# A change to a kernel

A Trainium2 kernel in Tile for eight cores. Each change is traced through the code before it is run; then its result is given, and at the end why.

## The inputs

From the reference program:

~~~python
D_MODEL = 1024
BATCH = 1
SEQ = 1024
DEPTH = 1
PLE_DIM = 256
EPS = 1e-6
S5_WIDTH = D_MODEL
S5_GROUP = 16
S5_GROUPS = S5_WIDTH // S5_GROUP
S5_STATE = 64
DT_MIN = 1e-3
DT_MAX = 1e-1
LRU_WIDTH = D_MODEL
LRU_HEADS = max(4, LRU_WIDTH // 256)
LRU_BLOCK = LRU_WIDTH // LRU_HEADS
CONV_WIDTH = 4
CONV_PAD = (2, 1)
LRU_C = 8.0
FFN_HIDDEN = -(-8 * D_MODEL // (3 * 256)) * 256
IN_COLS = S5_WIDTH + 2 * LRU_WIDTH + 2 * D_MODEL
SPLITS = [S5_WIDTH, S5_WIDTH + LRU_WIDTH, S5_WIDTH + 2 * LRU_WIDTH, S5_WIDTH + 2 * LRU_WIDTH + D_MODEL]
kernel_name = "hybrid_s5_rglru_gated_encoder_block"
_first_inputs = setup_float32
_narrow_inputs = setup_float32
~~~

## The kernel

This version passes the check below. Parts that the changes do not touch are left out, as marked.

~~~python
# ... lines 1 to 19 stand in the diff
        "s5_b_re": (None, None, a, None, None),
        "s5_b_im": (None, None, a, None, None),
        "s5_c_re": (None, None, a, None, None),
        "s5_c_im": (None, None, a, None, None),
        "s5_d": (None, a),
        "lru_conv_w": (None, None, h),
        "lru_conv_b": (None, h),
        "lru_wa": (None, None, h, None, "hbm"),
        "lru_wx": (None, None, h, None, "hbm"),
# ... lines 29 to 32 left out
def kernel(tc, ins, outs):
    nc = tc.nc
    V, S, G, PE, SY = nc.vector, nc.scalar, nc.gpsimd, nc.tensor, nc.sync
# ... lines 36 to 38 left out
    def stream(dst, src, depth=3):
        i = SY.dma_start(out=dst, in_=src)
        if len(chain) >= depth:
            tc.add_manual_dep(i.ins, chain[-depth].ins.name, SYNC, reason="stream depth")
        chain.append(i)
        return i
    def tt(e, o, a, b, op):
        return e.tensor_tensor(out=o, in0=a, in1=b, op=op)
    def mul(e, o, a, b):
        return tt(e, o, a, b, OP.mult)
    def add(e, o, a, b):
        return tt(e, o, a, b, OP.add)
    def sub(e, o, a, b):
        return tt(e, o, a, b, OP.subtract)
    def ts(e, o, a, s1, s2, o0, o1):
        return e.tensor_scalar(out=o, in0=a, scalar1=s1, scalar2=s2, op0=o0, op1=o1)
# ... lines 55 to 69 stand in the diff
        V.memset(mhalf[:], -0.5)
        hpi = keep.tile([128, 1], F32, name="hpi")
        V.memset(hpi[:], TWO_PI / 4)
        send1 = keep.tile([128, 8, 128], BF, name="send1")
        send2 = keep.tile([128, 8, 128], BF, name="send2")
        send3 = keep.tile([128, 8, 2, 128], BF, name="send3")
# ... lines 76 to 78 left out
        pt = keep.tile([128, 256], BF, name="pt")
        gf = keep.tile([128, 1024], BF, name="gf")
        st = keep.tile([128, 8], F32, name="st")
        P2 = keep.tile([128, 48], F32, name="P2")
        cw, cb, gbias, al, sd = P2[:, 0:8], P2[:, 8:10], P2[:, 10:14], P2[:, 14:16], P2[:, 16:17]
        glub32, gffn, gple = P2[:, 17:25], P2[:, 25:33], P2[:, 33:41]
# ... lines 85 to 98 stand in the diff
        ):
            px_cm = tc.sbuf_pool(name="px", bufs=1)
            px = px_cm.__enter__()
            wi = px.tile([128, 8, 768], BF, name="wi")
            uT = px.tile([128, 8, 8, 128], BF, name="uT")
            pr1 = p1.tile([128, 128], BF, name="pr1")
            pr2 = p1.tile([128, 128], BF, name="pr2")
            ldr = p1.tile([128, 2], BF, name="ldr")
            V.memset(pr1[:], 0.0)
            V.memset(pr2[:], 0.0)
            def flat(n):
                return ins[n][0].rearrange("d g p -> (d g p)").rearrange("(q e) -> q e", e=128)
            SY.dma_start(out=pr1[0:8, :], in_=flat("s5_lambda_re"))
            S.dma_start(out=pr1[8:16, :], in_=flat("s5_lambda_im"))
            S.dma_start(out=ldr[32:40, :], in_=ins["s5_log_dt"][0].rearrange("d (a b) -> (d a) b", b=2))
            SY.dma_start(out=pr1[16:24, :], in_=ins["g_mix"][0].rearrange("(k p) -> k p", p=128))
# ... lines 115 to 117 left out
            def bflat(n):
                return ins[n][0].rearrange("d g p h -> (d g) p h").rearrange("(q b) p h -> (b p) q h", b=2)
            S.dma_start(out=bre[:], in_=bflat("s5_b_re"))
            S.dma_start(out=bim[:], in_=bflat("s5_b_im"))
            w_in = wview("w_in")
            def load_wi(dst, src0, n):
                SY.dma_start(out=wi[:, :, dst : dst + n], in_=w_in[:, :, bass.ds(src0, n)])
            load_wi(0, pid * 128, 128)
            for ri, n in enumerate(("s5_c_re", "s5_c_im")):
                S.dma_start(out=cn[:, ri], in_=ins[n][0].rearrange("d g h p -> (g h) d p"))
            load_wi(128, (pid - pid % 2) * 128 + 1024, 256)
            wga = p1.tile([128, 2, 2, 2, 128], BF, name="wga")
            row = 0
            for n, v in (
# ... lines 132 to 134 left out
                ("lru_bx", lambda t: t[0]),
                ("lru_a_logit", lambda t: t[0]),
                ("s5_d", lambda t: t[:, :]),
                ("s5_glu_b", lambda t: t[0].rearrange("(k p) -> k p", p=128)),
                ("g_ffn", lambda t: t[0].rearrange("(k p) -> k p", p=128)),
# ... lines 140 to 149 stand in the diff
            for j in range(3):
# ... lines 151 to 174 stand in the diff
                    repeat="R p f -> S p R f",
                )
                cc.wait_inc(rv, 16, acquire=[uT[:]])
                gather = cc.last_trigger
            first = []
            for t, n in ((w_glu, "s5_glu_w"), (w_ao, "w_a_out"), (w_bo, "w_b_out"), (w_o[:], "w_o")):
                v = wview(n)
                for k in range(0, 8, 2):
                    i = stream(t[:, k : k + 2, :], v[:, k : k + 2, :])
                    if len(first) < 3:
# ... lines 185 to 200 stand in the diff
            f8 = p1.tile([128, 8], F32, name="f8")
            t8 = p1.tile([128, 8], F32, name="t8")
            r8 = p1.tile([128, 8], F32, name="r8")
            kk = p1.tile([128, 128], F32, name="kk")
            G.iota(kk[:], [[1, 128]], base=0, channel_multiplier=0, allow_small_or_imprecise_dtypes=True)
            S.activation(dt[:], ldt, AF.Exp)
            mul(V, zr[:], lre, dt[:])
            V.scalar_tensor_tensor(out=f0[:], in0=lim, scalar=INV_2PI, in1=dt[:], op0=OP.mult, op1=OP.mult)
            frac(V, f0[:], f0[:], t8[:])
            ts(V, f8[:], f0[:], 8.0, None, OP.mult, OP.bypass)
            frac(V, f8[:], f8[:], t8[:])
            S.activation(r8[:], zr[:], AF.Exp, scale=8.0)
# ... lines 213 to 217 left out
            kb = kk[:, None, 0:9].to_broadcast([128, 8, 9])
            mul(V, mag[:], zr[:, :, None].to_broadcast([128, 8, 9]), kb)
            S.activation(mag[:], mag[:], AF.Exp)
            mul(V, an[:], f0[:, :, None].to_broadcast([128, 8, 9]), kb)
            frac(V, an[:], an[:], tn[:])
            S.activation(pwi[:], an[:], AF.Sin, scale=TWO_PI)
            S.activation(an[:], an[:], AF.Abs)
            S.activation(pwr[:], an[:], AF.Sin, scale=-TWO_PI, bias=hpi[:])
# ... lines 226 to 231 left out
            mul(
                G,
                big1[:],
                f8[:, :, None].to_broadcast([128, 8, 128]),
                kk[:, None, :].to_broadcast([128, 8, 128]),
            )
            frac(V, big1[:], big1[:], big2[:])
            S.activation(sinT[:], big1[:], AF.Sin, scale=TWO_PI)
            S.activation(big1[:], big1[:], AF.Abs)
            S.activation(cosT[:], big1[:], AF.Sin, scale=-TWO_PI, bias=hpi[:])
            rT = p1.tile([128, 8, 128], F32, name="rT")
            S.copy(rT[:], r8[:, :, None].to_broadcast([128, 8, 128]))
            G.memset(rT[:, :, 0:1], 0.0)
            den = p1.tile([128, 8], F32, name="den")
            wr = p1.tile([128, 8], F32, name="wr")
            wim = p1.tile([128, 8], F32, name="wim")
            nr = p1.tile([128, 8], F32, name="nr")
            mul(V, den[:], lre, lre)
            mul(V, t8[:], lim, lim)
            add(V, den[:], den[:], t8[:])
            V.reciprocal(out=den[:], in_=den[:])
            ts(V, nr[:], pwr[:, :, 1], -1.0, None, OP.add, OP.bypass)
            ni = pwi[:, :, 1]
            mul(V, wr[:], nr[:], lre)
            mul(V, t8[:], ni, lim)
            add(V, wr[:], wr[:], t8[:])
            mul(V, wr[:], wr[:], den[:])
            mul(V, wim[:], ni, lre)
            mul(V, t8[:], nr[:], lim)
            sub(V, wim[:], wim[:], t8[:])
# ... lines 262 to 265 left out
            wrb = wr[:, :, None].to_broadcast([128, 8, 16])
            wib = wim[:, :, None].to_broadcast([128, 8, 16])
            mul(V, bbr[:], bre[:], wrb)
            mul(V, tb[:], bim[:], wib)
            sub(V, bbr[:], bbr[:], tb[:])
            mul(V, bbi[:], bim[:], wrb)
            mul(V, tb[:], bre[:], wib)
            add(V, bbi[:], bbi[:], tb[:])
            pbr = p1.tile([128, 8, 8], F32, name="pbr")
            pbi = p1.tile([128, 8, 8], F32, name="pbi")
            for o, i in ((pbr, pwr), (pbi, pwi)):
                V.tensor_copy(o[:, 0:4, :], i[:, 0:4, 7::-1])
# ... lines 278 to 298 stand in the diff
                for b in range(2):
# ... lines 300 to 366 stand in the diff
                for k in range(8):
                    PE.matmul(
                        m[:],
                        lhsT=wi[:, k, col : col + 128],
                        rhs=uT[:, half * 4 : half * 4 + 4, k, :],
                        start=(k == 0),
                        stop=(k == 7),
                    )
                return m
            for half in range(2):
                m = ps.tile([128, 512], F32, name="mm", tag="mm", bufs=4)
                for s4 in range(4):
                    s = half * 4 + s4
                    for k in range(8):
                        PE.matmul(
# ... lines 382 to 384 left out
                            start=(k == 0),
                            stop=(k == 7),
                        )
                V.tensor_copy(
                    ua[:, :, half * 4 : half * 4 + 4, :],
# ... lines 390 to 406 stand in the diff
                vr = ps.tile([128, 4, 128], F32, name="vr", tag="vr", bufs=1)
                vi = ps.tile([128, 4, 128], F32, name="vi", tag="vi", bufs=1)
                for a in range(4):
                    for b in range(2):
                        rhs = U[:, 2 * a + b, :] if d == 0 else U[:, 2 * a + b, ::-1]
                        for ri, v in ((0, vr), (1, vi)):
                            PE.matmul(
                                v[b * 64 : b * 64 + 64, a, :],
                                lhsT=bT[:, ri, d * 4 + a, b * 64 : b * 64 + 64],
                                rhs=rhs,
# ... lines 417 to 422 stand in the diff
                mul(V, m[0][:], vr[:], cs)
                mul(V, m[1][:], vi[:], sn)
                mul(V, m[2][:], vi[:], cs)
                mul(V, m[3][:], vr[:], sn)
                add(V, m[0][:], m[0][:], m[1][:])
                sub(V, m[2][:], m[2][:], m[3][:])
                z = [p1.tile([128, 4, 128], BF, name=f"z{i}", tag=f"z{i}", bufs=1) for i in range(2)]
                rr = rT[:, d * 4 : d * 4 + 4, :].rearrange("p a c -> p (a c)")
                for zz, ww in ((z[0], m[0]), (z[1], m[2])):
                    V.tensor_tensor_scan(
# ... lines 433 to 436 left out
                        op0=OP.mult,
                        op1=OP.add,
                    )
                m = [p1.tile([128, 4, 128], BF, name=f"rot{i}", tag=f"rot{i}", bufs=1) for i in range(4)]
                mul(V, m[0][:], z[0][:], cs)
                mul(V, m[1][:], z[1][:], sn)
                mul(V, m[2][:], z[1][:], cs)
                mul(V, m[3][:], z[0][:], sn)
                for ri, (x0, x1, op) in enumerate(((m[0], m[1], OP.subtract), (m[2], m[3], OP.add))):
                    if d == 0:
# ... lines 447 to 452 stand in the diff
                    V.tensor_scalar_mul(dg[:, t, j, :], ident[:], cw[:, t * 2 + j : t * 2 + j + 1])
            na = p1.tile([128, 2], F32, name="na")
            sc = p1.tile([128, 2], F32, name="sc")
            sc2 = p1.tile([128, 2], F32, name="sc2")
            hb = p1.tile([128, 4], F32, name="hb")
            ts(V, hb[:], gbias, 0.5, None, OP.mult, OP.bypass)
            ts(V, na[:], al, -1.0, None, OP.mult, OP.bypass)
            tt(V, na[:], na[:], al, OP.min)
            S.activation(sc[:], na[:], AF.Exp)
            S.activation(sc[:], sc[:], AF.Ln, bias=1.0)
            ts(V, na[:], al, -1.0, 0.0, OP.mult, OP.max)
            add(V, sc[:], sc[:], na[:])
            ts(V, sc2[:], sc[:], -8.0, None, OP.mult, OP.bypass)
            ts(V, sc[:], sc[:], -4.0, None, OP.mult, OP.bypass)
            xc = p1.tile([128, 2, 1024], BF, name="xc")
            for j in range(2):
                for b in range(2):
                    m = ps.tile([128, 512], F32, name="mm", tag="mm", bufs=4)
                    for t in range(4):
                        PE.matmul(
                            m[:],
                            lhsT=dg[:, t, j, :],
                            rhs=xb[:, j, b * 512 + t : b * 512 + t + 512],
                            start=(t == 0),
                            stop=(t == 3),
                        )
                    S.activation(xc[:, j, b * 512 : b * 512 + 512], m[:], AF.Identity, bias=cb[:, j : j + 1])
            xo = p1.tile([128, 1024], BF, name="xo")
# ... lines 481 to 489 stand in the diff
                            PE.matmul(
                                m[:],
                                lhsT=wga[:, gi, d, k, :],
                                rhs=xc[:, k, b * 512 : b * 512 + 512],
# ... lines 494 to 496 left out
                        S.activation(
                            (r_[d] if gi == 0 else i_[d])[:, b * 512 : b * 512 + 512],
                            m[:],
                            AF.Tanh,
# ... lines 501 to 546 stand in the diff
                V.tensor_tensor_scan(
                    out=hh[:, d, ::sl],
                    data0=a_[d][:, ::sl],
                    data1=vv_[:, d, ::sl],
                    initial=0.0,
# ... lines 552 to 567 stand in the diff
        with tc.collective(replica_groups=ALL, shared_outs=[recv1[:], recv2[:], recv3[:]], sems=3) as cc:
            r1, r2, r3 = cc.sems
            cc.remote_dma_broadcast_einops(recv2[:], send2[:], remote_sem=r2, rearrange="R P S F -> S P R F")
            cc.wait_inc(r2, 16, acquire=[recv2[:]])
            cc.remote_dma_broadcast_einops(
                recv3[:].rearrange("p r a f -> p r (a f)"),
                send3[:].rearrange("p r a f -> p r (a f)"),
                remote_sem=r3,
                rearrange="R P S F -> S P R F",
            )
            cc.wait_inc(r3, 16, acquire=[recv3[:]])
            cc.remote_dma_broadcast_einops(recv1[:], send1[:], remote_sem=r1, rearrange="R P S F -> S P R F")
            cc.wait_inc(r1, 16, acquire=[recv1[:]])
        with (
# ... lines 582 to 598 stand in the diff
                            lhsT=w[:, k, (m0 + i) * 128 : (m0 + i + 1) * 128],
                            rhs=rhs(k),
                            start=(k == 0),
                            stop=(k == 7),
                        )
                return acc
            for h in range(2):
                acc = wstat(w_glu, lambda k: recv2[:, k, :], h * 4)
                for i in range(4):
                    S.activation(
                        sg[:, h * 4 + i, :], acc[:, i, :], AF.Sigmoid, bias=glub32[:, h * 4 + i : h * 4 + i + 1]
                    )
                mul(V, ya[:, h * 4 : h * 4 + 4, :], sg[:, h * 4 : h * 4 + 4, :], recv2[:, h * 4 : h * 4 + 4, :])
            mg = p2.tile([128, 8, 128], BF, name="mg")
            mb = p2.tile([128, 8, 128], BF, name="mb", tag="sg")
            for h in range(2):
                acc = wstat(w_ao, lambda k: ya[:, k, :], h * 4)
                sl = slice(h * 4, h * 4 + 4)
                mul(V, mg[:, sl, :], acc[:], recv3[:, sl, 0, :])
            for h in range(2):
                acc = wstat(w_bo, lambda k: recv1[:, k, :], h * 4)
                sl = slice(h * 4, h * 4 + 4)
# ... lines 621 to 631 stand in the diff
                for k in range(8):
                    PE.matmul(
# ... lines 634 to 643 stand in the diff
                vv = p2.tile([128, 1024], BF, name=name + "n", tag="vn")
                V.tensor_scalar_mul(vv[:], h[:], r)
                tp = ps.tile([128, 8, 128], BF, name="tp2", tag="tp2", bufs=1)
                for k in range(8):
                    PE.transpose(tp[:, k, :], vv[:, k * 128 : k * 128 + 128], ident[:])
                vT = p2.tile([128, 8, 128], BF, name=name + "T", tag="vT")
                for h_ in range(2):
                    sl = slice(h_ * 4, h_ * 4 + 4)
                    mul(V, vT[:, sl, :], tp[:, sl, :], g[:, sl, None].to_broadcast([128, 4, 128]))
                return vT
            tp = ps.tile([128, 8, 128], BF, name="tp2", tag="tp2", bufs=1)
            for k in range(2):
                PE.transpose(tp[:, k, :], pt[:, k * 128 : k * 128 + 128], ident[:])
# ... lines 657 to 691 stand in the diff
                for k in range(2):
                    PE.matmul(
                        o[:], lhsT=pT[:, k, :], rhs=w_pp[:, k, n * 512 : n * 512 + 512], start=(k == 0), stop=(k == 1)
                    )
                S.copy(pp[:, n * 512 : n * 512 + 512], o[:])
            nT = norm_t(h2, gple, 4, "n")
            gp = h1
            for n in range(2):
                c = slice(n * 512, n * 512 + 512)
                o = ps.tile([128, 512], F32, name="acc", tag="acc", bufs=6)
                for k in range(8):
                    PE.matmul(o[:], lhsT=nT[:, k, :], rhs=w_pg[:, k, c], start=(k == 0), stop=(k == 7))
                S.activation(gp[:, c], o[:], AF.Sigmoid)
                mul(V, gp[:, c], gp[:, c], pp[:, c])
                add(V, gp[:, c], gp[:, c], h2[:, c])
            r = rstd(gp[:], 6, jk[:])
            fo = p2.tile([128, 2, 512], BF, name="fo")
            every = p2.tile([128, 2, 8, 512], BF, name="every", tag="wr")
            ov = out[0].rearrange("(c s) d -> c s d", s=8)
            with tc.collective(replica_groups=ALL, shared_outs=[every[:]], sems=2) as cc:
                for n in range(2):
                    c = slice(n * 512, n * 512 + 512)
                    V.scalar_tensor_tensor(
                        out=fo[:, n], in0=gp[:, c], scalar=r, in1=gf[:, c], op0=OP.mult, op1=OP.mult
                    )
                    cc.remote_dma_broadcast_einops(
                        every[:, n], fo[:, n], remote_sem=cc.sems[n], repeat="R p f -> S p R f"
                    )
                    cc.wait_inc(cc.sems[n], 16, acquire=[every[:, n]])
            for n in range(2):
                (S if n else SY).dma_start(out=ov[:, :, n * 512 : n * 512 + 512], in_=every[:, n])
~~~

## The check

Each version is built for the chip and then run in the instruction-level simulator with its race detector on. The run must end, and the outputs must be finite and agree with the reference within bounds. A version can fail by a data race, a semaphore race, a deadlock, NaN or inf, wrong values, a read of memory that it has not written, or a refusal by the build. The simulator fills memory that was never written with NaN and refuses most reads of bytes that still belong to an earlier tile. Tile gives a tile its slot at its first write; tiles of one tag take their slots in the order in which the code first writes them, while other ready work may be reordered; a deadlock over slots is found when the kernel is built. The race detector takes semaphore waits and drains, with what follows from them, as order. Queue order serves between TensorE's matmuls and transposes, except in the row-tile case below; on another engine it does not order a compute instruction's write after an earlier compute instruction's read, whatever the distance. It also counts as data races, when nothing orders them, two engines on one PSUM bank and 32-partition quadrant, reads included; two matmuls from different row tiles of one tiling mode into one bank and quadrant; and two Pool instructions in which different Q7 cores both read or both write the same 16 partitions, the cores being counted from each operand's start partition. A wait on an engine's compute instruction covers its earlier compute instructions. Most reads of SBUF or PSUM bytes last written under another tensor's name are refused, padding included.

## Change 1, to the kernel above

~~~diff
--- before.py
+++ after.py
@@ -1,19 +1,22 @@
 import concourse.bass as bass
 from concourse import mybir
 from concourse.masks import make_identity
+from concourse.replica_groups import get_cc_xor_peer_info
 BF = mybir.dt.bfloat16
 F32 = mybir.dt.float32
 AF = mybir.ActivationFunctionType
 OP = mybir.AluOpType
 MAGIC = 12582912.0
 TWO_PI = 6.283185
-TILEPOS = False
 INV_2PI = 0.15915494309189535
 ALL = [list(range(8))]
 def input_shard_spec():
     a = ("core_a", "core_b", "hbm")
     h = ("core_a", "core_b")
     return {
+        "w_ff_gate": (None, None, "hbm"),
+        "w_ff_up": (None, None, "hbm"),
+        "w_ff_down": (None, "hbm", None),
         "s5_lambda_re": (None, None, a, None),
         "s5_lambda_im": (None, None, a, None),
         "s5_log_dt": (None, None, a),
@@ -55,15 +58,17 @@
     def frac(e, o, a, tmp):
         ts(e, tmp, a, MAGIC, MAGIC, OP.add, OP.subtract)
         sub(e, o, a, tmp)
-    pid = SY.partition_id()
-    pidv = V.partition_id()
     with (
         tc.sbuf_pool(name="keep", bufs=1) as keep,
         tc.sbuf_pool(name="wearly", bufs=1) as we,
     ):
         xo2 = keep.tile([128, 1024], BF, name="xo2")
-        x_view = ins["x"][0].rearrange("(c s) d -> c s d", s=8)
-        SY.dma_start(out=xo2[:], in_=x_view[:, bass.ds(pid, 1), :].rearrange("c s d -> c (s d)"))
+        pid = SY.partition_id()
+        SY.dma_start(
+            out=xo2[:],
+            in_=ins["x"][0].rearrange("(c s) d -> c s d", s=8)[:, bass.ds(pid, 1), :].rearrange("c s d -> c (s d)"),
+        )
+        pidv = V.partition_id()
         ident = keep.tile([128, 128], BF, name="ident")
         make_identity(nc, ident[:])
         mhalf = keep.tile([128, 1], F32, name="mhalf")
@@ -85,14 +90,18 @@
         wA = we.tile([128, 24, 1024], BF, name="wA", tag="wA")
         w_glu, w_ao, w_bo = wA[:, 0:8, :], wA[:, 8:16, :], wA[:, 16:24, :]
         w_o = we.tile([128, 8, 1024], BF, name="w_o", tag="wo")
-        def rstd(h, i, jk):
-            S.activation(jk, h, AF.Square, accum_out=st[:, i : i + 1])
+        def rstd(h, i, jk, act=True):
+            if act:
+                S.activation(jk, h, AF.Square, accum_out=st[:, i : i + 1])
+            else:
+                V.tensor_tensor_reduce(
+                    out=jk, in0=h, in1=h, scale=1.0, scalar=0.0, op0=OP.mult, op1=OP.add, accum_out=st[:, i : i + 1]
+                )
             ts(V, st[:, i : i + 1], st[:, i : i + 1], 1.0 / 1024, 1e-6, OP.mult, OP.add)
             tt(G, st[:, i + 1 : i + 2], st[:, i : i + 1], mhalf[:], OP.pow)
             return st[:, i + 1 : i + 2]
         def wview(n):
             return ins[n][0].rearrange("(k p) n -> p k n", p=128)
-        w_gup = [wview("w_ff_gate"), wview("w_ff_up")]
         with (
             tc.sbuf_pool(name="p1", bufs=1, side="right") as p1,
             tc.psum_pool(name="ps1", bufs=1) as ps,
@@ -140,10 +149,10 @@
                 ("g_ple", lambda t: t[0].rearrange("(k p) -> k p", p=128)),
             ):
                 view = v(ins[n])
-                G.dma_start(out=pr2[row : row + view.shape[0], :], in_=view)
+                SY.dma_start(out=pr2[row : row + view.shape[0], :], in_=view)
                 row += view.shape[0]
             for gi, n in enumerate(("lru_wa", "lru_wx")):
-                G.dma_start(
+                SY.dma_start(
                     out=wga[:, gi].rearrange("p d k n -> p (d k) n"),
                     in_=ins[n][0].rearrange("d o (k p) n -> p (d o k) n", p=128),
                 )
@@ -151,24 +160,26 @@
                 load_wi(384 + j * 128, pid * 128 + 2048 + j * 1024, 128)
             u = p1.tile([128, 1024], BF, name="u", tag="u")
             junk = p1.tile([128, 1024], BF, name="junk", tag="gb")
+            mine = p1.tile([128, 8, 128], BF, name="mine")
+            P1 = p1.tile([128, 40], F32, name="P1")
+            with tc.high_priority():
+                r = rstd(xo2[:], 0, junk[:], act=False)
+                V.tensor_scalar_mul(u[:], xo2[:], r)
+                tpu = ps.tile([128, 8, 128], BF, name="tp", tag="tp", bufs=2)
+                for k in range(8):
+                    PE.transpose(tpu[:, k, :], u[:, k * 128 : k * 128 + 128], ident[:])
             V.tensor_copy(
                 pr1[32:40, :].rearrange("q (b p) -> q b p", b=2), ldr[32:40, :, None].to_broadcast([8, 2, 64])
             )
-            P1 = p1.tile([128, 40], F32, name="P1")
             tp = ps.tile([128, 8, 128], BF, name="tp", tag="tp", bufs=2)
             PE.transpose(tp[:, 0, :], pr1[:], ident[:])
-            V.tensor_copy(P1[:], tp[:, 0, 0:40])
-            lre, lim, gmix, ldt = P1[:, 0:8], P1[:, 8:16], P1[:, 16:24], P1[:, 32:40]
-            r = rstd(xo2[:], 0, junk[:])
-            V.tensor_scalar_mul(u[:], xo2[:], r)
-            mine = p1.tile([128, 8, 128], BF, name="mine")
-            tp = ps.tile([128, 8, 128], BF, name="tp", tag="tp", bufs=2)
-            for k in range(8):
-                PE.transpose(tp[:, k, :], u[:, k * 128 : k * 128 + 128], ident[:])
-            mul(V, mine[:], tp[:], gmix[:, :, None].to_broadcast([128, 8, 128]))
+            with tc.high_priority():
+                V.tensor_copy(P1[:], tp[:, 0, 0:40])
+                lre, lim, gmix, ldt = P1[:, 0:8], P1[:, 8:16], P1[:, 16:24], P1[:, 32:40]
+                mul(V, mine[:], tpu[:], gmix[:, :, None].to_broadcast([128, 8, 128]))
             with tc.collective(replica_groups=ALL, shared_outs=[uT[:]], sems=1) as cc:
                 (rv,) = cc.sems
-                trig = cc.remote_dma_broadcast_einops(
+                cc.remote_dma_broadcast_einops(
                     uT[:].rearrange("p s k c -> p s (k c)"),
                     mine[:].rearrange("p k c -> p (k c)"),
                     remote_sem=rv,
@@ -185,16 +196,24 @@
                         tc.add_manual_dep(i.ins, gather.ins.name, SYNC, reason="after the gather")
                         first.append(i)
             tp = ps.tile([128, 8, 128], BF, name="tp", tag="tp", bufs=2)
+            PE.transpose(tp[:, 0, :], pr2[:], ident[:])
+            V.tensor_copy(P2[:], tp[:, 0, 0:48])
+            tp = ps.tile([128, 8, 128], BF, name="tp", tag="tp", bufs=2)
             for ri in range(2):
                 for d in range(2):
                     for b in range(2):
                         PE.transpose(tp[b * 64 : b * 64 + 64, ri * 2 + d, :], cn[:, ri, d, :], ident[:])
             cT = p1.tile([128, 2, 8, 16], F32, name="cT")
             for b in range(2):
-                S.copy(
-                    cT[b * 64 : b * 64 + 64].rearrange("p r (d a) h -> p (r d) a h", d=2),
-                    tp[b * 64 : b * 64 + 64, 0:4, :].rearrange("p e (a b h) -> p e a b h", a=4, b=2)[:, :, :, b, :],
-                )
+                for ri in range(2):
+                    S.activation(
+                        cT[b * 64 : b * 64 + 64, ri].rearrange("p (d a) h -> p d a h", d=2),
+                        tp[b * 64 : b * 64 + 64, ri * 2 : ri * 2 + 2, :].rearrange(
+                            "p e (a b h) -> p e a b h", a=4, b=2
+                        )[:, :, :, b, :],
+                        AF.Copy,
+                        scale=-1.0 if ri else 1.0,
+                    )
             dt = p1.tile([128, 8], F32, name="dt")
             zr = p1.tile([128, 8], F32, name="zr")
             f0 = p1.tile([128, 8], F32, name="f0")
@@ -278,21 +297,16 @@
                 V.tensor_copy(o[:, 4:8, :], i[:, 4:8, 0:8])
             sh4 = [128, 8, 8, 16]
             bp = p1.tile([128, 2, 8, 8, 16], BF, name="bp", tag="bp")
-            tm = [p1.tile([128, 8, 8, 16], F32, name=f"tm{i}", tag="t" + "CDAB"[i]) for i in range(4)]
+            tm = [p1.tile([128, 8, 8, 16], F32, name=f"tm{i}", tag="t" + "AB"[i]) for i in range(2)]
             pbrb, pbib = (t[:, :, :, None].to_broadcast(sh4) for t in (pbr, pbi))
             bbrb, bbib = (t[:, :, None, :].to_broadcast(sh4) for t in (bbr, bbi))
-            mul(G, tm[0][:], pbrb, bbrb)
-            mul(G, tm[1][:], pbib, bbib)
-            sub(G, bp[:, 0], tm[0][:], tm[1][:])
-            mul(V, tm[2][:], pbrb, bbib)
-            mul(V, tm[3][:], pbib, bbrb)
-            add(V, bp[:, 1], tm[2][:], tm[3][:])
-            bT = p1.tile([128, 2, 8, 128], BF, name="bT", tag="bT")
-            for ri in (1, 0):
-                tp = ps.tile([128, 8, 128], BF, name="tp", tag="tp", bufs=2)
-                for q in range(8):
-                    PE.transpose(tp[:, q, :], bp[:, ri, q, :, :], ident[:])
-                S.copy(bT[:, ri], tp[:])
+            mul(V, tm[0][:], pbrb, bbrb)
+            mul(V, tm[1][:], pbib, bbib)
+            sub(V, bp[:, 0], tm[0][:], tm[1][:])
+            tm = [p1.tile([128, 8, 8, 16], F32, name=f"tm{i}", tag="t" + "AB"[i]) for i in range(2)]
+            mul(V, tm[0][:], pbrb, bbib)
+            mul(V, tm[1][:], pbib, bbrb)
+            add(V, bp[:, 1], tm[0][:], tm[1][:])
             bb2 = p1.tile([128, 2, 8, 32], BF, name="bb2")
             G.memset(bb2[:], 0.0)
             for ri, t in ((0, bbr), (1, bbi)):
@@ -300,67 +314,15 @@
                     S.copy(bb2[b * 64 : b * 64 + 64, ri, :, b * 16 : b * 16 + 16], t[b * 64 : b * 64 + 64])
             sh5 = [128, 8, 9, 16]
             ck = p1.tile([128, 2, 8, 9, 16], BF, name="ck", tag="ck")
-            tq = [p1.tile([128, 8, 9, 16], F32, name=f"tq{i}", tag="t" + "ABCD"[i]) for i in range(4)]
             pwrb, pwib = (t[:, :, :, None].to_broadcast(sh5) for t in (pwr, pwi))
             crb, cib = (cT[:, r_, :, None, :].to_broadcast(sh5) for r_ in range(2))
-            mul(V, tq[0][:], pwrb, crb)
-            mul(V, tq[1][:], pwib, cib)
-            sub(V, ck[:, 0], tq[0][:], tq[1][:])
-            mul(V, tq[2][:], pwrb, cib)
-            mul(G, tq[3][:], pwib, crb)
-            V.scalar_tensor_tensor(out=ck[:, 1], in0=tq[2][:], scalar=-1.0, in1=tq[3][:], op0=OP.mult, op1=OP.subtract)
-            cbd = p1.tile([128, 2, 8, 2, 8, 16], BF, name="cbd")
-            G.memset(cbd[:], 0.0)
-            for ri in range(2):
-                for b in range(2):
-                    pr = slice(b * 64, b * 64 + 64)
-                    S.copy(cbd[pr, ri, 0:4, b, :, :], ck[pr, ri, 0:4, 1:9, :])
-                    S.copy(cbd[pr, ri, 4:8, b, :, :], ck[pr, ri, 4:8, 8:0:-1, :])
-            kps = ps.tile([128, 512], F32, name="mm", tag="mm", bufs=4)
-            for d in range(2):
-                for a in range(4):
-                    for ri in range(2):
-                        PE.matmul(
-                            kps[a * 32 : a * 32 + 32, d * 128 : d * 128 + 128],
-                            lhsT=bb2[:, ri, d * 4 + a, :],
-                            rhs=ck[:, ri, d * 4 + a, 0:8, :],
-                            start=(ri == 0),
-                            stop=(ri == 1),
-                            **({"tile_position": (0, a * 32)} if TILEPOS else {}),
-                        )
-            tp = ps.tile([128, 8, 128], BF, name="tp", tag="tp", bufs=2)
-            PE.transpose(tp[:, 0, :], pr2[:], ident[:])
-            V.tensor_copy(P2[:], tp[:, 0, 0:48])
-            eyeh = p1.tile([128, 16], F32, name="eyeh")
-            V.tensor_reduce(
-                out=eyeh[:], in_=ident[:].rearrange("p (g h) -> p h g", g=8), axis=mybir.AxisListType.X, op=OP.add
-            )
-            kext = p1.tile([128, 15, 16], BF, name="kext")
-            kpv = kps[:, 0:256].rearrange("p (d t h) -> p d t h", d=2, t=8)
-            V.tensor_copy(kext[:, 8:15, :], kpv[:, 0, 1:8, :])
-            V.tensor_copy(kext[:, 0:7, :], kpv[:, 1, 7:0:-1, :])
-            V.scalar_tensor_tensor(
-                out=eyeh[:], in0=eyeh[:], scalar=sd, in1=kpv[:, 0, 0, :], op0=OP.mult, op1=OP.add
-            )
-            add(V, kext[:, 7, :], eyeh[:], kpv[:, 1, 0, :])
-            kd = nc.dram_tensor("kd_scratch", [128, 240], BF)
-            S.dma_start(out=kd[:], in_=kext[:].rearrange("p t h -> p (t h)"))
-            toe = p1.tile([128, 8, 128], BF, name="toe")
-            kdv = kd[:].rearrange("(g h) e -> h g e", h=16)
-            for s in range(8):
-                (S if s % 2 else SY).dma_start(
-                    out=toe[s * 16 : s * 16 + 16, :, :],
-                    in_=kdv[:, :, (7 - s) * 16 : (7 - s) * 16 + 128],
-                )
-            S.dma_start(
-                out=pt[:],
-                in_=ins["p"][0, 0].rearrange("(c s) d -> c s d", s=8)[:, bass.ds(S.partition_id(), 1), :].rearrange(
-                    "c s d -> c (s d)"
-                ),
-            )
-            S.dma_start(out=gf[:], in_=ins["g_final"][:].partition_broadcast(128))
+            for ri, (c0, c1, op) in enumerate(((crb, cib, OP.add), (cib, crb, OP.subtract))):
+                tq = [p1.tile([128, 8, 9, 16], F32, name=f"tq{i}", tag="t" + "CD"[i]) for i in range(2)]
+                mul(G, tq[0][:], pwrb, c0)
+                mul(G, tq[1][:], pwib, c1)
+                tt(G, ck[:, ri], tq[0][:], tq[1][:], op)
             xb = p1.tile([128, 2, 1032], BF, name="xb", tag="xb")
-            G.memset(xb[:], 0.0)
+            V.memset(xb[:], 0.0)
             ua = p1.tile([128, 8, 8, 16], BF, name="ua", tag="u")
             def proj(col, half):
                 m = ps.tile([128, 512], F32, name="mm", tag="mm", bufs=4)
@@ -390,17 +352,24 @@
                     m[:].rearrange("p (s g h) -> p g s h", s=4, g=8),
                 )
             U = p1.tile([128, 8, 128], BF, name="U")
-            tp = ps.tile([128, 8, 128], BF, name="tp", tag="tp", bufs=2)
-            for g in range(8):
-                PE.transpose(tp[:, g, :], ua[:, g, :, :], ident[:])
-            V.tensor_copy(U[:], tp[:])
-            for half in range(2):
+            def xbproj(half):
                 for j in range(2):
                     m = proj(128 + j * 128, half)
                     S.copy(
                         xb[:, j, 2:1026].rearrange("p (c s) -> p s c", s=8)[:, half * 4 : half * 4 + 4, :],
                         m[:].rearrange("p (s c) -> p s c", s=4),
                     )
+            xbproj(0)
+            tp = ps.tile([128, 8, 128], BF, name="tp", tag="tp", bufs=2)
+            for g in range(8):
+                PE.transpose(tp[:, g, :], ua[:, g, :, :], ident[:])
+            V.tensor_copy(U[:], tp[:])
+            bT = p1.tile([128, 2, 8, 128], BF, name="bT", tag="bT")
+            for ri in range(2):
+                tp = ps.tile([128, 8, 128], BF, name="tp", tag="tp", bufs=2)
+                for q in range(8):
+                    PE.transpose(tp[:, q, :], bp[:, ri, q, :, :], ident[:])
+                S.copy(bT[:, ri], tp[:])
             xst = p1.tile([128, 2, 8, 128], BF, name="xst", tag="xst")
             G.memset(xst[:], 0.0)
             for d in range(2):
@@ -417,6 +386,8 @@
                                 start=True,
                                 stop=True,
                             )
+                if d == 0:
+                    xbproj(1)
                 cs = cosT[:, d * 4 : d * 4 + 4, :]
                 sn = sinT[:, d * 4 : d * 4 + 4, :]
                 m = [p1.tile([128, 4, 128], BF, name=f"rot{i}", tag=f"rot{i}", bufs=1) for i in range(4)]
@@ -447,6 +418,44 @@
                         tt(V, xst[:, ri, 0:4, 1:128], x0[:, :, 0:127], x1[:, :, 0:127], op)
                     else:
                         tt(V, xst[:, ri, 4:8, 0:127], x0[:, :, 126::-1], x1[:, :, 126::-1], op)
+            gb = p1.tile([128, 8, 128], BF, name="gb", tag="gb")
+            def gateb(half):
+                m = proj(384, half)
+                S.activation(
+                    gb[:, half * 4 : half * 4 + 4, :], m[:].rearrange("p (s c) -> p s c", s=4), AF.Gelu_apprx_tanh
+                )
+            kps = ps.tile([128, 512], F32, name="mm", tag="mm", bufs=4)
+            for d in range(2):
+                for a in range(4):
+                    for ri in range(2):
+                        PE.matmul(
+                            kps[a * 32 : a * 32 + 32, d * 128 : d * 128 + 128],
+                            lhsT=bb2[:, ri, d * 4 + a, :],
+                            rhs=ck[:, ri, d * 4 + a, 0:8, :],
+                            start=(ri == 0),
+                            stop=(ri == 1),
+                        )
+            eyeh = p1.tile([128, 16], F32, name="eyeh")
+            V.tensor_reduce(
+                out=eyeh[:], in_=ident[:].rearrange("p (g h) -> p h g", g=8), axis=mybir.AxisListType.X, op=OP.add
+            )
+            kext = p1.tile([128, 15, 16], BF, name="kext")
+            kpv = kps[:, 0:256].rearrange("p (d t h) -> p d t h", d=2, t=8)
+            V.tensor_copy(kext[:, 8:15, :], kpv[:, 0, 1:8, :])
+            V.tensor_copy(kext[:, 0:7, :], kpv[:, 1, 7:0:-1, :])
+            V.scalar_tensor_tensor(
+                out=eyeh[:], in0=eyeh[:], scalar=sd, in1=kpv[:, 0, 0, :], op0=OP.mult, op1=OP.add
+            )
+            add(V, kext[:, 7, :], eyeh[:], kpv[:, 1, 0, :])
+            kd = nc.dram_tensor("kd_scratch", [128, 240], BF)
+            G.dma_start(out=kd[:], in_=kext[:].rearrange("p t h -> p (t h)"))
+            toe = p1.tile([128, 8, 128], BF, name="toe")
+            kdv = kd[:].rearrange("(g h) e -> h g e", h=16)
+            for s in range(8):
+                (S if s % 2 else G).dma_start(
+                    out=toe[s * 16 : s * 16 + 16, :, :],
+                    in_=kdv[:, :, (7 - s) * 16 : (7 - s) * 16 + 128],
+                )
             dg = p1.tile([128, 4, 2, 128], BF, name="dg")
             for t in range(4):
                 for j in range(2):
@@ -481,9 +490,9 @@
             V.tensor_copy(xo[:], xc[:, bass.ds(pidv % 2, 1), :].rearrange("p a t -> p (a t)"))
             r_ = [p1.tile([128, 1024], F32, name=f"r{d}", tag="tA" if d == 0 else "tB") for d in range(2)]
             a_ = [p1.tile([128, 1024], F32, name=f"a{d}", tag="tC" if d == 0 else "tD") for d in range(2)]
-            i_ = [p1.tile([128, 1024], F32, name=f"i{d}", tag="bp" if d == 0 else "ck") for d in range(2)]
-            for d in range(2):
-                for gi in range(2):
+            i_ = [p1.tile([128, 1024], F32, name=f"i{d}") for d in range(2)]
+            for gi in range(2):
+                for d in range(2):
                     for b in range(2):
                         m = ps.tile([128, 512], F32, name="mm", tag="mm", bufs=4)
                         for k in range(2):
@@ -501,46 +510,51 @@
                             bias=hb[:, gi * 2 + d : gi * 2 + d + 1],
                             scale=0.5,
                         )
+            mt = p1.tile([128, 2, 1024], BF, name="mt", tag="bT")
+            vv_ = p1.tile([128, 2, 1024], BF, name="vv_", tag="xb")
             for d in range(2):
                 S.activation(a_[d][:], r_[d][:], AF.Exp, scale=sc[:, d : d + 1], bias=sc[:, d : d + 1])
                 S.activation(r_[d][:], r_[d][:], AF.Exp, scale=sc2[:, d : d + 1], bias=sc2[:, d : d + 1])
+                V.scalar_tensor_tensor(
+                    out=vv_[:, d], in0=i_[d][:], scalar=1.0, in1=xo[:], op0=OP.add, op1=OP.mult
+                )
+            for d in range(2):
+                ts(V, r_[d][:], r_[d][:], 1.0, 1.0, OP.min, OP.subtract)
+                S.activation(mt[:, d], r_[d][:], AF.Sqrt, scale=-0.25)
             ga = p1.tile([128, 8, 8, 16], BF, name="ga")
             for a in range(4):
                 y = ps.tile([128, 256], F32, name="y", tag="mm", bufs=4)
-                def ymm(d, ri, first, last):
-                    PE.matmul(
-                        y[:], lhsT=xst[:, ri, d * 4 + a, :], rhs=cbd[:, ri, d * 4 + a], start=first, stop=last
-                    )
-                ymm(0, 0, True, False)
                 for b in range(2):
-                    PE.matmul(
-                        y[:, b * 128 : b * 128 + 128],
-                        lhsT=U[:, 2 * a + b, :],
-                        rhs=toe[:, 2 * a + b, :],
-                        start=False,
-                        stop=False,
-                    )
-                ymm(0, 1, False, False)
-                ymm(1, 0, False, False)
-                ymm(1, 1, False, True)
+                    yb = y[:, b * 128 : b * 128 + 128]
+                    pr = slice(b * 64, b * 64 + 64)
+                    PE.matmul(yb, lhsT=U[:, 2 * a + b, :], rhs=toe[:, 2 * a + b, :], start=True, stop=False)
+                    for n, (d, ri) in enumerate(((0, 0), (0, 1), (1, 0), (1, 1))):
+                        q = d * 4 + a
+                        PE.matmul(
+                            yb,
+                            lhsT=xst[pr, ri, q, :],
+                            rhs=ck[pr, ri, q, 8:0:-1, :] if d else ck[pr, ri, q, 1:9, :],
+                            start=False,
+                            stop=(n == 3),
+                        )
                 S.activation(
                     ga[:, :, a * 2 : a * 2 + 2, :].rearrange("p t g h -> p g t h"),
                     y[:].rearrange("p (g t h) -> p g t h", g=2, t=8),
                     AF.Gelu_apprx_tanh,
                 )
+            gateb(0)
             tp = ps.tile([128, 8, 128], BF, name="tp", tag="tp", bufs=2)
             for s in range(8):
                 PE.transpose(tp[:, s, :], ga[:, s, :, :], ident[:])
-            V.tensor_copy(send2[:], tp[:])
-            mt = p1.tile([128, 2, 1024], BF, name="mt", tag="bT")
-            vv_ = p1.tile([128, 2, 1024], BF, name="vv_", tag="xb")
-            hh = p1.tile([128, 2, 1024], BF, name="hh", tag="xst")
-            for d in range(2):
-                ts(V, r_[d][:], r_[d][:], 1.0, 1.0, OP.min, OP.subtract)
-                S.activation(mt[:, d], r_[d][:], AF.Sqrt, scale=-0.25)
-                V.scalar_tensor_tensor(
-                    out=vv_[:, d], in0=i_[d][:], scalar=1.0, in1=xo[:], op0=OP.add, op1=OP.mult
-                )
+            S.copy(send2[:], tp[:])
+            gateb(1)
+            for half in range(2):
+                for j in range(2):
+                    m = proj(512 + j * 128, half)
+                    S.activation(
+                        send3[:, half * 4 : half * 4 + 4, j, :], m[:].rearrange("p (r c) -> p r c", r=4), AF.Sigmoid
+                    )
+            hh = p1.tile([128, 2, 1024], BF, name="hh")
             for d in range(2):
                 mul(V, vv_[:, d], vv_[:, d], mt[:, d])
                 sl = 1 if d == 0 else -1
@@ -552,16 +566,6 @@
                     op0=OP.mult,
                     op1=OP.add,
                 )
-            gb = p1.tile([128, 8, 128], BF, name="gb", tag="gb")
-            for half in range(2):
-                for j in range(3):
-                    m = proj(384 + j * 128, half)
-                    mv = m[:].rearrange("p (s c) -> p s c", s=4)
-                    hs = slice(half * 4, half * 4 + 4)
-                    if j == 0:
-                        S.activation(gb[:, hs, :], mv, AF.Gelu_apprx_tanh)
-                    else:
-                        S.activation(send3[:, hs, j - 1, :], mv, AF.Sigmoid)
             add(V, hh[:, 0], hh[:, 0], hh[:, 1])
             mul(V, send1[:], hh[:, 0].rearrange("p (c s) -> p s c", s=8), gb[:])
             px_cm.__exit__(None, None, None)
@@ -582,17 +586,25 @@
             tc.sbuf_pool(name="p2", bufs=1, side="right", reuse_waits="tile") as p2,
             tc.psum_pool(name="ps2", bufs=1) as ps,
         ):
-            NB = 22
-            wr = p2.tile([128, NB, 8, 256], BF, name="w_gu", tag="wr")
-            blocks = [wr[:, b] for b in range(NB)]
-            for b in range(NB):
-                f = b // 2
-                stream(blocks[b], w_gup[b % 2][:, :, f * 256 : f * 256 + 256])
+            SY.dma_start(
+                out=pt[:],
+                in_=ins["p"][0, 0].rearrange("(c s) d -> c s d", s=8)[:, bass.ds(pid, 1), :].rearrange(
+                    "c s d -> c (s d)"
+                ),
+            )
+            SY.dma_start(out=gf[:], in_=ins["g_final"][:].partition_broadcast(128))
+            w_gu = [p2.tile([128, 8, 1408], BF, name=f"w_gu{w}", tag="wr" if w == 0 else "wu") for w in range(2)]
+            w_gv = [wview("w_ff_gate"), wview("w_ff_up")]
+            FB = ((0, 4), (4, 4), (8, 3))
+            for f, n in FB:
+                for w in range(2):
+                    c = slice(f * 128, (f + n) * 128)
+                    stream(w_gu[w][:, :, c], w_gv[w][:, :, c])
             ya = p2.tile([128, 8, 128], BF, name="ya")
             sg = p2.tile([128, 8, 128], BF, name="sg", tag="sg")
-            def wstat(w, rhs, m0):
+            def wstat(w, rhs, m0, n=4):
                 acc = ps.tile([128, 4, 128], F32, name="acc", tag="acc", bufs=6)
-                for i in range(4):
+                for i in range(n):
                     for k in range(8):
                         PE.matmul(
                             acc[:, i, :],
@@ -621,11 +633,15 @@
                 mul(V, mb[:, sl, :], acc[:], recv3[:, sl, 1, :])
                 add(V, mg[:, sl, :], mg[:, sl, :], mb[:, sl, :])
             wD = we.tile([128, 24, 1024], BF, name="wD", tag="wA")
-            w_d, w_pp = wD[:, 0:22, :], wD[:, 22:24, :]
+            w_d, w_pp, w_pg = wD[:, 0:11, :], wD[:, 11:13, :], wD[:, 13:21, :]
             v = wview("w_ff_down")
-            for k in range(0, 22, 2):
-                stream(w_d[:, k : k + 2, :], v[:, k : k + 2, :])
+            for k in range(0, 11, 2):
+                n = min(2, 11 - k)
+                stream(w_d[:, k : k + n, :], v[:, k : k + n, :])
             stream(w_pp, wview("w_ple_proj"))
+            v = wview("w_ple_gate")
+            for k in range(0, 8, 2):
+                stream(w_pg[:, k : k + 2, :], v[:, k : k + 2, :])
             h1 = p2.tile([128, 1024], F32, name="h1")
             for n in range(2):
                 o = ps.tile([128, 512], F32, name="acc", tag="acc", bufs=6)
@@ -634,10 +650,6 @@
                         o[:], lhsT=mg[:, k, :], rhs=w_o[:, k, n * 512 : n * 512 + 512], start=(k == 0), stop=(k == 7)
                     )
                 add(V, h1[:, n * 512 : n * 512 + 512], o[:], xo2[:, n * 512 : n * 512 + 512])
-            w_pg = we.tile([128, 8, 1024], BF, name="w_pg", tag="wo")
-            v = wview("w_ple_gate")
-            for k in range(0, 8, 2):
-                stream(w_pg[:, k : k + 2, :], v[:, k : k + 2, :])
             jk = p2.tile([128, 1024], BF, name="jk")
             def norm_t(h, g, i, name):
                 r = rstd(h[:], i, jk[:])
@@ -657,35 +669,52 @@
             pT = p2.tile([128, 2, 128], BF, name="pT")
             V.tensor_copy(pT[:], tp[:, 0:2, :])
             vT = norm_t(h1, gffn, 2, "v")
-            hT = p2.tile([128, 22, 128], BF, name="hT")
-            for f in range(11):
-                gu = ps.tile([128, 2, 2, 128], F32, name="acc", tag="acc", bufs=6)
-                for w in range(2):
-                    for i in range(2):
-                        for k in range(8):
-                            PE.matmul(
-                                gu[:, w, i, :],
-                                lhsT=blocks[2 * f + w][:, k, i * 128 : i * 128 + 128],
-                                rhs=vT[:, k, :],
-                                start=(k == 0),
-                                stop=(k == 7),
-                            )
-                sl_ = p2.tile([128, 2, 128], BF, name="silu", tag="silu", bufs=2)
-                S.activation(sl_[:], gu[:, 0], AF.Silu)
-                mul(V, hT[:, 2 * f : 2 * f + 2, :], sl_[:], gu[:, 1])
+            vP = p2.tile([128, 8, 128], BF, name="vP")
+            dn = p2.tile([128, 1024], BF, name="dn")
+            dP = p2.tile([128, 1024], BF, name="dP")
             h2 = p2.tile([128, 1024], F32, name="h2")
-            acc2 = [ps.tile([128, 512], F32, name="acc", tag="acc", bufs=6) for n in range(2)]
-            for k in range(22):
+            def hidden(rhs, hT):
+                for f, n in FB:
+                    ag = wstat(w_gu[0], rhs, f, n)
+                    au = wstat(w_gu[1], rhs, f, n)
+                    sl_ = p2.tile([128, 4, 128], BF, name="silu", tag="silu", bufs=2)
+                    S.activation(sl_[:, 0:n], ag[:, 0:n], AF.Silu)
+                    mul(V, hT[:, f : f + n, :], sl_[:, 0:n], au[:, 0:n])
+            def down(hT):
+                o = [ps.tile([128, 512], F32, name="acc", tag="acc", bufs=6) for n in range(2)]
                 for n in range(2):
-                    PE.matmul(
-                        acc2[n][:],
-                        lhsT=hT[:, k, :],
-                        rhs=w_d[:, k, n * 512 : n * 512 + 512],
-                        start=(k == 0),
-                        stop=(k == 21),
-                    )
-            for n in range(2):
-                add(V, h2[:, n * 512 : n * 512 + 512], acc2[n][:], h1[:, n * 512 : n * 512 + 512])
+                    for k in range(11):
+                        PE.matmul(
+                            o[n][:],
+                            lhsT=hT[:, k, :],
+                            rhs=w_d[:, k, n * 512 : n * 512 + 512],
+                            start=(k == 0),
+                            stop=(k == 10),
+                        )
+                return o
+            def to_peer(cc, sem, dst, src):
+                for arm in tc.SwitchCoreId([mybir.EngineType.Pool], n=128):
+                    peer = get_cc_xor_peer_info(arm.logical, 1, node_id_4=arm.node_id_4)
+                    cc.remote_dma(
+                        dst, src, remote_sem=sem, pid=peer.peer_pid, routing_id=peer.peer_routing_id, dma_engine_mask=peer.peer_dma_mask
+                    )
+                n = bin(peer.peer_dma_mask).count("1")
+                cc.wait_inc(sem, n, acquire=[dst])
+            with tc.collective(replica_groups=ALL, shared_outs=[vP[:], dP[:]], sems=2) as cc:
+                to_peer(cc, cc.sems[0], vP[:], vT[:])
+                hO = p2.tile([128, 11, 128], BF, name="hO")
+                hP = p2.tile([128, 11, 128], BF, name="hP")
+                hidden(lambda k: vT[:, k, :], hO)
+                hidden(lambda k: vP[:, k, :], hP)
+                o = down(hP)
+                for n in range(2):
+                    S.copy(dn[:, n * 512 : n * 512 + 512], o[n][:])
+                to_peer(cc, cc.sems[1], dP[:], dn[:])
+                o = down(hO)
+                for n in range(2):
+                    c = slice(n * 512, n * 512 + 512)
+                    add(V, h2[:, c], o[n][:], h1[:, c])
+                    add(V, h2[:, c], h2[:, c], dP[:, c])
             pp = p2.tile([128, 1024], F32, name="pp")
             for n in range(2):
                 o = ps.tile([128, 512], F32, name="acc", tag="acc", bufs=6)
~~~

### Trace

1. The hunks in order.
- Imports gain `get_cc_xor_peer_info`; `TILEPOS` goes; three FFN weights become "hbm" shards.
- `pid`/`pidv` move; `rstd` gains a VectorE arm; `w_gup` goes.
- `pr2` and `wga` loads go from G to SY.
- The norm, `tpu` (tag "tp"), `P1` and `mine` are reordered under high priority.
- `pr2` is transposed earlier; `cT` is written by four scaled copies.
- `tm` and `tq` use two tags each; `ck` moves to Pool; `cbd` goes; `bT` transposes move.
- `xbproj`, `gateb`, `kps`, `kext` and `toe` move; `kd` DMAs go from S/SY to G/S.
- `i_` and `hh` lose shared tags; gates run gi-outer; `y` uses 64-row operands.
- `pt`/`gf` load in p2; `w_gu` holds 1408 columns; `wstat` takes n; `w_pg` lies in `wD`.
- The FFN is split between two cores, with `vP`, `dP`, `dn`, `hO`, `hP` and two sends.

2. Does SY accept the `pr2` and `wga` loads? The Trainium skill's DMA page ties casts to GpSimd. `pr1` is BF and takes `s5_lambda_re` and `g_mix` over SY; `wi`, `wA` and `xo2` take weights and x over SY as well. These parameters are therefore BF in DRAM, and the moved ones come from the same setup. No printed line shows a different dtype for them.

3. Is the "tp" tag (two slots) a cycle? `tpu` takes slot 0. The `pr1` transpose takes slot 1, needing DMAs, the memset and the copy of `pr1`, and `ident`. `P1` reads slot 1 and `mine` reads `tpu` with `gmix`; both then free. The `pr2` tile needs one of those, then the `cn` tile, `U`, `bT` twice and `ga`. Each reader but `mine` depends only on earlier tiles, and `mine` needs besides only the tile in slot 1, so it closes. High priority changes order among ready work only.

4. `rstd(..., act=False)`: V writes `junk` and `st[:, 0:1]` (fp32), then V scales and G takes the power, as before. Two SBUF inputs are the same tensor, so both start in quadrant 0.

5. Are the signs of `ck` kept? `cT[:, 1]` is now -ci. Real part: pwr·cr + pwi·(-ci), the old difference. Imaginary part, ri=1: c0=`cib`, c1=`crb`, subtract, giving -pwr·ci - pwi·cr; the old `scalar_tensor_tensor` gave (-1·pwr·ci) - pwi·cr. Equal. Every Pool operand starts at partition 0, so each core keeps its own 16 partitions. The `bp` formulas are unchanged; the second `tm` pair waits for release of tags tA/tB, all readers being V.

6. "mm" tag order (four slots): two `ua`, two `xbproj(0)`, two `xbproj(1)`, `kps`, four conv, eight gates, four `y`, then `gateb` and `send3`. `kps` is read by V without needing a later mm tile: `sd` comes from `P2`, done early. `y` waits for `toe`, which waits for `kext`, which is earlier. No slot waits on a later one.
`kd` is written from G and read from G and S; the skill's DMA page says queue placement does not order these. The printed code creates `kd` with the same `dram_tensor` call, and the old version already had the write on S and reads on S and SY, different queues, which needed tracked waits. The dependency goes by access, not by the issuing engine.

7. The `y` accumulation. For a=0, b=0: a K=128 matmul of `U[:, 0]` and `toe[:, 0]` with start=True into `y[:, 0:128]`, then four with `xst[0:64]` and `ck[0:64]`, start=False. For b=1: K=128 with start=True into `y[:, 128:256]`, then four with partitions 64 to 127. Values: the removed `cbd` was zero off its b block, so dropping the other 64 rows changes nothing; the slices 1:9 and 8:0:-1 match. The b=1 start clears the bits of the whole bank on four quadrants, but group b=0 has finished by then and only bits are cleared, per the Trainium skill's PSUM page. Values hold.

8. Do the two row tiles race? Rows 0–63 and rows 64–127 both write one bank (1 KiB of fp32, all quadrants). The last row-0 matmul of b=0 and the first row-64 matmul of b=1 are not neighbours: the `toe` matmul of b=1, K=128, stands between. It uses all rows, hence shares rows with both sides and is not a different row tile of their mode. Queue order serves row-0 to full, and full to row-64, which chains. If the detector demanded a semaphore for the pair itself despite the chain, it would report a race; the printed rule excepts only order across row tiles. Between a=0 and a=1 the bank differs, and with four slots four `y` tiles do not share one; a reused bank comes after a ScalarE read. This stays the main residual risk.

9. Operands: `lhsT` and `rhs` both start at `pr`, 0 or 64, both legal row positions. The reversed moving operand has the precedent `U[:, ..., ::-1]` on PE.

10. Gates: gi=0 writes `r_`, gi=1 writes `i_`. `a_` and the second Exp read `r_` before `ts` rewrites it. `vv_` (tag xb) follows the conv matmuls' reads; `mt` (tag bT) follows the `vr`/`vi` matmuls. `hh` is written over all 1024 columns for each d before the add. `gb` is written by halves 0 and 1 before `send1`. All ordered by tile accesses.

11. Space. p1: `cbd` gives back 8192 bytes; `i_` adds 8192 and `hh` 4096. Net growth is about 3 KiB, since tags tA and tB no longer hold `tq` and shrink by 512 bytes each, the total resting on left-out lines. p2: two `w_gu` are 2 × 22528 = 45056 against 90112. `wD`: 11 + 2 + 8 = 21 of 24 rows; `w_pp` at 11:13 and `w_pg` at 13:21 are written before use.

12. FFN. 2816/2 = 1408 = 11 × 128; `FB` covers 4+4+3. `wstat(..., 8, 3)` writes `acc[:, 0:3]` and readers take 0:3. The loads cover columns 0–512, 512–1024 and 1024–1408. `down` runs k 0 to 10, and `w_d` loads 2,2,2,2,2,1. Each core computes half the hidden units for its own and its peer's tokens; `dP` holds the peer's half for own tokens. h2 = own half + h1 + `dP`. "hbm" pairs agree with `pid - pid % 2`, so XOR 1 is the right peer.

13. The exchange. `vP` and `dP` are separate tiles, listed in `shared_outs`, each with its own semaphore and an acquire before its reads. `dn` is fully written before its send, and the second send does not wait on the peer's second. Both cores send `vT` before waiting for `vP`, so there is no circle. The expected count is the bit count of the last arm's mask; it is right if every mask has the same number of bits. The Trainium skill does not say; no printed line contradicts it.

14. `pt` and `gf` are written in p2 before the `pt` transposes and the final scaling; nothing reads them in p1.

15. Weighing: no certain fault was met. The riskiest new access is the pair of 64-row tiles on one `y` bank, closed by the full-height `toe` matmul with start=True between them. Next come the peer count and the unseen SBUF total. The forecast is a pass, with a PSUM race as the likeliest miss.

Verdict before the run: it passes the check (chance of passing: 64 in 100).

### Result

The version failed with a data race.

~~~text
concourse.bass_interp.WorkerRaceCondition: Worker process crashed during simulation: 1 (exit code 1), 2 (exit code 1), 3 (exit code 1), 4 (exit code 1), 5 (exit code 1), 6 (exit code 1), 7 (exit code 1), 8 (exit code 1)
Worker 1 raised bass_rust.PsumBankConflict: PSUM bank conflict (core 0): PE WRITE(y_700) and the earlier PE WRITE(y_700) both use PSUM bank 3, partitions 0-31, and nothing orders them: the earlier instruction is PE instruction #446 and engine PE is only synchronized with PE instructions through #436. PSUM collision: two Tensor Engine matmuls from different row tiles (stationary operands at SBUF partitions 0 and 64, tiling mode 64x128) write the same PSUM bank quadrant (partitions 0-127 and 0-127) without ordering. The PE array runs different row tiles of one tiling mode concurrently; on trn2 t [cut]
Prior Instruction I-705 :  PE Matmult out=[dt.float32@y_700_set:[[256, 128], [1, 128]]] in=[dt.bfloat16@ck_325_set+1856:[[2304, 64], [-16, 8], [1, 16]], dt.bfloat16@xst_459_set+1536:[[2048, 64], [1, 128]]] start_tensor_calc=False stop_tensor_calc=True tile_size=(64, 128) tile_position=(0, 0) ldweights=False  layer=timed_kernel
Current Instruction I-707 :  PE Matmult out=[dt.float32@y_700_set+128:[[256, 128], [1, 128]]] in=[dt.bfloat16@ck_325_set+147472:[[2304, 64], [1, 128]], dt.bfloat16@xst_459_set+131072:[[2048, 64], [1, 128]]] start_tensor_calc=False stop_tensor_calc=False tile_size=(64, 128) tile_position=(64, 0) ldweights=False  layer=timed_kernel
Prior Instruction Traceback:
File "kernel.py", line 533, in kernel
PE.matmul(
Current Instruction Traceback:
File "kernel.py", line 533, in kernel
PE.matmul(
~~~

## Trying a fix

The message reports a PSUM bank conflict, not an ordinary data race: I-705 and I-707 both write `y_700` in bank 3, with stationary operands at partitions 0 and 64 in mode 64x128. I-705 (`stop_tensor_calc=True`) is the last matmul of b=0; I-707 writes 128 columns further and is the first 64-row matmul of b=1. Only the full-height `toe` matmul stands between them. Step 8 saw this pair and let queue order chain through that matmul, but PE is synchronized only through #436, and queue order does not serve across row tiles. `y` holding both halves in one bank, now written by matmuls on `pr` slices, set this off. The repair must give each row tile its own bank; separate tiles do so and keep the 64-row operands. The message's text is cut after "on trn2 t".

~~~diff
--- before.py
+++ after.py
@@ -524,7 +524,7 @@
             ga = p1.tile([128, 8, 8, 16], BF, name="ga")
             for a in range(4):
-                y = ps.tile([128, 256], F32, name="y", tag="mm", bufs=4)
                 for b in range(2):
-                    yb = y[:, b * 128 : b * 128 + 128]
+                    y = ps.tile([128, 128], F32, name="y", tag="mm", bufs=4)
+                    yb = y[:]
                     pr = slice(b * 64, b * 64 + 64)
                     PE.matmul(yb, lhsT=U[:, 2 * a + b, :], rhs=toe[:, 2 * a + b, :], start=True, stop=False)
@@ -538,9 +538,9 @@
                             stop=(n == 3),
                         )
-                S.activation(
-                    ga[:, :, a * 2 : a * 2 + 2, :].rearrange("p t g h -> p g t h"),
-                    y[:].rearrange("p (g t h) -> p g t h", g=2, t=8),
-                    AF.Gelu_apprx_tanh,
-                )
+                    S.activation(
+                        ga[:, :, a * 2 + b, :],
+                        y[:].rearrange("p (t h) -> p t h", t=8),
+                        AF.Gelu_apprx_tanh,
+                    )
             gateb(0)
             tp = ps.tile([128, 8, 128], BF, name="tp", tag="tp", bufs=2)
~~~

Each `y` tile now sees only the full-height matmul and one row tile, and two live tiles have different banks. Reuse of a slot among the four of tag "mm" waits for the ScalarE read, which waited for the earlier matmuls, so it is ordered by semaphore. Eight small tiles replace four and no bank is added. The column order t, h is kept. The main remaining risk is a second fault in the peer exchange, whose expected count no run has yet reached. Chance of passing: 70 in 100.

The patched version failed with a semaphore race.

~~~text
concourse.bass_interp.WorkerRaceCondition: Worker process crashed during simulation: 1 (exit code 1), 2 (exit code 1), 3 (exit code 1), 4 (exit code 1), 5 (exit code 1), 6 (exit code 1), 7 (exit code 1), 8 (exit code 1)
Worker 1 raised bass_rust.SemaphoreRace: core 6 (I-1893) increments semaphore 255:monotonic_255 from 48 to 50 and is ordered neither after Pool (I-1145)'s wait for it >= 48 nor after core 3 (I-1138) (incremented it to 34), core 1 (I-1138) (incremented it to 36), core 0 (I-1138) (incremented it to 38), core 5 (I-1138) (incremented it to 40), core 6 (I-1138) (incremented it to 42), core 2 (I-1138) (incremented it to 44), core 4 (I-1138) (incremented it to 46), core 7 (I-1138) (incremented it to 48), which that wait counted: on hardware it may land first and be what that wait saw instead.
(The other workers' errors are in this exception's `raised`, and on stderr.)
~~~

### A second try, on top of the first

The first fault is gone: no PSUM conflict shows, and a semaphore race that it hid does. Semaphore 255 gains 2 per core; Pool (I-1145) waits for 48 after the eight I-1138. That likely makes it the ready count of `ALL`, 16 per collective, with the exchange of `vP` and `dP` as third and the send of `every` as fourth. Core 6's I-1893 raises 48 to 50. In a broadcast every core hears from all others; `to_peer` hears only from the XOR-1 peer. Core 6 can thus enter the fourth collective without any order after the receiver's wait or the other cores' increments there. The repair must remove that later round. One collective over both exchanges does; `every` then needs its own tag, since sharing "wr" would make readiness wait for reads of `w_gu[0]` that need `vP`.

~~~diff
--- before.py
+++ after.py
@@ -701,5 +701,6 @@
                 n = bin(peer.peer_dma_mask).count("1")
                 cc.wait_inc(sem, n, acquire=[dst])
-            with tc.collective(replica_groups=ALL, shared_outs=[vP[:], dP[:]], sems=2) as cc:
+            every = p2.tile([128, 2, 8, 512], BF, name="every")
+            with tc.collective(replica_groups=ALL, shared_outs=[vP[:], dP[:], every[:]], sems=4) as cc:
                 to_peer(cc, cc.sems[0], vP[:], vT[:])
                 hO = p2.tile([128, 11, 128], BF, name="hO")
@@ -716,27 +717,25 @@
                     add(V, h2[:, c], o[n][:], h1[:, c])
                     add(V, h2[:, c], h2[:, c], dP[:, c])
-            pp = p2.tile([128, 1024], F32, name="pp")
-            for n in range(2):
-                o = ps.tile([128, 512], F32, name="acc", tag="acc", bufs=6)
-                for k in range(2):
-                    PE.matmul(
-                        o[:], lhsT=pT[:, k, :], rhs=w_pp[:, k, n * 512 : n * 512 + 512], start=(k == 0), stop=(k == 1)
-                    )
-                S.copy(pp[:, n * 512 : n * 512 + 512], o[:])
-            nT = norm_t(h2, gple, 4, "n")
-            gp = h1
-            for n in range(2):
-                c = slice(n * 512, n * 512 + 512)
-                o = ps.tile([128, 512], F32, name="acc", tag="acc", bufs=6)
-                for k in range(8):
-                    PE.matmul(o[:], lhsT=nT[:, k, :], rhs=w_pg[:, k, c], start=(k == 0), stop=(k == 7))
-                S.activation(gp[:, c], o[:], AF.Sigmoid)
-                mul(V, gp[:, c], gp[:, c], pp[:, c])
-                add(V, gp[:, c], gp[:, c], h2[:, c])
-            r = rstd(gp[:], 6, jk[:])
-            fo = p2.tile([128, 2, 512], BF, name="fo")
-            every = p2.tile([128, 2, 8, 512], BF, name="every", tag="wr")
-            ov = out[0].rearrange("(c s) d -> c s d", s=8)
-            with tc.collective(replica_groups=ALL, shared_outs=[every[:]], sems=2) as cc:
+                pp = p2.tile([128, 1024], F32, name="pp")
+                for n in range(2):
+                    o = ps.tile([128, 512], F32, name="acc", tag="acc", bufs=6)
+                    for k in range(2):
+                        PE.matmul(
+                            o[:], lhsT=pT[:, k, :], rhs=w_pp[:, k, n * 512 : n * 512 + 512], start=(k == 0), stop=(k == 1)
+                        )
+                    S.copy(pp[:, n * 512 : n * 512 + 512], o[:])
+                nT = norm_t(h2, gple, 4, "n")
+                gp = h1
+                for n in range(2):
+                    c = slice(n * 512, n * 512 + 512)
+                    o = ps.tile([128, 512], F32, name="acc", tag="acc", bufs=6)
+                    for k in range(8):
+                        PE.matmul(o[:], lhsT=nT[:, k, :], rhs=w_pg[:, k, c], start=(k == 0), stop=(k == 7))
+                    S.activation(gp[:, c], o[:], AF.Sigmoid)
+                    mul(V, gp[:, c], gp[:, c], pp[:, c])
+                    add(V, gp[:, c], gp[:, c], h2[:, c])
+                r = rstd(gp[:], 6, jk[:])
+                fo = p2.tile([128, 2, 512], BF, name="fo")
+                ov = out[0].rearrange("(c s) d -> c s d", s=8)
                 for n in range(2):
                     c = slice(n * 512, n * 512 + 512)
@@ -745,7 +744,7 @@
                     )
                     cc.remote_dma_broadcast_einops(
-                        every[:, n], fo[:, n], remote_sem=cc.sems[n], repeat="R p f -> S p R f"
-                    )
-                    cc.wait_inc(cc.sems[n], 16, acquire=[every[:, n]])
+                        every[:, n], fo[:, n], remote_sem=cc.sems[2 + n], repeat="R p f -> S p R f"
+                    )
+                    cc.wait_inc(cc.sems[2 + n], 16, acquire=[every[:, n]])
             for n in range(2):
                 (S if n else SY).dma_start(out=ov[:, :, n * 512 : n * 512 + 512], in_=every[:, n])
~~~

With one collective for both exchanges, no core signals ready after the count of 48, so no increment can land in place of a counted one. The data counts use four slots of one collective. `every` takes 16384 bytes of its own, while the two `w_gu` tiles use 45056 bytes less than the old weight tile. Risks are a limit on four slots in one collective, slot reuse from the earlier collectives, and the peer count. Chance of passing: 66 in 100.

The patched version passed the check.

The pass confirms that separate `y` banks and one merged collective leave no race in the simulator; the patched version was not run on a chip. It cures both faults and keeps the 64-row operands and the split FFN. It gives up the reuse of tag "wr": `every` holds 16384 bytes of its own. Twice "must" claims too much: "must give each row tile its own bank" and "must remove that later round"; added order would also do.

## Why change 1 failed

The first rule stands in the check: queue order serves between TensorE's matmuls and transposes, "except in the row-tile case below". In the check a full-height matmul between two row tiles counts only as queue order, so it adds none. Before the change `xst[:, ri, d * 4 + a, :]` and `cbd[:, ri, d * 4 + a]` spanned all 128 rows, and `y` met a single row tile. On a chip the case stays open here: the Trainium skill's PSUM page reports a measured error for two TensorE writes from different row tiles of one tiling mode into one bank and quadrant, and no run shown here tried on a chip whether a full-height matmul between them keeps them apart.

The second rule concerns counts. An increment that a wait for at least a count did not include is safe when it is ordered after that wait, or after the increments that the wait counted. A collective in which each core takes data from one peer gives neither towards the other six cores. Before the change the collectives carried all-to-all pushes, so receiving from every core showed that every core had passed its own wait. The patched version has no ready round after the pairwise exchange.

The trace in hindsight. Step 8 met the exact pair, then closed it with "Queue order serves row-0 to full, and full to row-64, which chains." That transitivity was assumed; the check offers no exemption for a full-height matmul in between. The code showed the rest: one `y` for both b, `pr` at 0 and 64, and no wait between the b trips. Step 8 named this as the main residual risk, and step 15 then called it closed. Step 9 passed `pr` as legal row positions without carrying that into the bank question.

Step 13 checked the exchange only between the two peers: separate semaphores, an acquire, no circle, the bit count. It did not ask what a core knows of the other six when it leaves a pairwise exchange and enters the next collective over `ALL`. The code showed that too: `replica_groups=ALL` on the FFN collective, sends that go only to the XOR-1 peer, and the collective over `every` right after. The patched version passed with the peer count as written, so that worry did not come true in the simulator.

To carry over. When a change cuts a matmul's contraction into partition slices starting at 0 and 64, check that the two row tiles of one tiling mode never write one PSUM bank and quadrant without a wait or an explicit drain between them, and do not take a full-height matmul between them as that order. When it adds an exchange between pairs inside a collective over all cores, check that the next collective's signals on the same semaphore are ordered after every core's wait or after the increments which that wait counted, since a pair orders only its two cores.
